# A change to a kernel

A Trainium2 kernel in Tile for eight cores. Each change is traced through the code before it is run; then its result is given, and at the end why.

## The inputs

From the reference program:

~~~python
D_MODEL = 1024
BATCH = 1
SEQ = 512
DEPTH = 2
N_MIXERS = 2
N_A = (DEPTH + 1) // 2
N_B = DEPTH // 2
HG_EXPAND = 128
HG_HEADS = D_MODEL // 128
HG_FDIM = HG_HEADS * HG_EXPAND
HG_VDIM = D_MODEL // HG_HEADS
HG_CHUNK = 64
FOX_HEAD_DIM = 64
FOX_HEADS = D_MODEL // FOX_HEAD_DIM
FOX_BLOCK = 128
D_FF = 4 * D_MODEL
N_MOD = 6
EPS = 1e-6
kernel_name = "hybrid_hgrn2_fox_adaln_block"
_drawn_inputs = setup_float32
def setup_float32(seed: int = 0) -> dict:
    key = jax.random.key(0)
    ks = jax.random.split(key, 20)
    D, F = D_MODEL, HG_FDIM
    nrm = jax.random.normal
    return {
        "x": nrm(ks[0], (BATCH, SEQ, D), jnp.float32),
        "c": nrm(ks[1], (BATCH, D), jnp.float32),
        "w_mod": nrm(ks[2], (DEPTH, D, N_MOD * D), jnp.float32) * (0.5 * D ** -0.5),
        "b_mod": nrm(ks[3], (DEPTH, N_MOD * D), jnp.float32) * 0.02,
        "norm1_w": 1.0 + 0.05 * nrm(ks[4], (DEPTH, D), jnp.float32),
        "norm2_w": 1.0 + 0.05 * nrm(ks[5], (DEPTH, D), jnp.float32),
        "hg_w_in": nrm(ks[6], (N_A, D, 2 * F + 2 * D), jnp.float32) * D ** -0.5,
        "hg_w_out": nrm(ks[7], (N_A, D, D), jnp.float32) * D ** -0.5,
        "hg_lb": 0.5 * nrm(ks[8], (DEPTH + 1, F), jnp.float32),
        "hg_gn_w": 1.0 + 0.05 * nrm(ks[9], (N_A, HG_VDIM), jnp.float32),
        "fox_w_in": nrm(ks[10], (N_B, D, 4 * D + FOX_HEADS), jnp.float32) * D ** -0.5,
        "fox_b_f": jax.random.uniform(ks[11], (N_B, FOX_HEADS), jnp.float32, 1.0, 4.0),
        "fox_qn_w": 1.0 + 0.05 * nrm(ks[12], (N_B, FOX_HEAD_DIM), jnp.float32),
        "fox_kn_w": 1.0 + 0.05 * nrm(ks[13], (N_B, FOX_HEAD_DIM), jnp.float32),
        "fox_w_out": nrm(ks[14], (N_B, D, D), jnp.float32) * D ** -0.5,
        "mlp_w1": nrm(ks[15], (DEPTH, D, D_FF), jnp.float32) * D ** -0.5,
        "mlp_w2": nrm(ks[16], (DEPTH, D_FF, D), jnp.float32) * D_FF ** -0.5,
        "final_w": 1.0 + 0.05 * nrm(ks[17], (D,), jnp.float32),
    }
def setup_float32(seed=0):
    import zlib
    import numpy as np
    out = dict(_drawn_inputs(seed))
    spreads = {}
    factors = {'norm1_w': 3.949,
     'hg_lb': 8.0,
     'hg_gn_w': 4.854,
     'fox_qn_w': 21.494,
     'fox_kn_w': 8.0,
     'norm2_w': 4.5}
    for name, (base, spread) in spreads.items():
        noise = np.random.default_rng([zlib.crc32(name.encode()), seed]).standard_normal(out[name].shape)
        drawn = base * np.exp(spread * noise) if base else spread * noise
        out[name] = __import__('jax').numpy.asarray(drawn.astype(out[name].dtype))
    for name, factor in factors.items():
        out[name] = (out[name] * factor).astype(out[name].dtype)
    return out
def setup_inputs():
    return {k: jnp.asarray(v).astype(jnp.bfloat16) for k, v in setup_float32(0).items()}
~~~

## The kernel

This version passes the check below. Parts that the changes do not touch are left out, as marked.

~~~python
import numpy as np
import concourse.bass as bass
from concourse import mybir
AF = mybir.ActivationFunctionType
ALU = mybir.AluOpType
AX = mybir.AxisListType
BF = mybir.dt.bfloat16
F32 = mybir.dt.float32
G = [list(range(8))]
R8 = ("core_a", "core_b", "hbm")
EPS = 1e-6
D, S = 1024, 512
NH = 2
N = S // NH
NB = N // 128
def input_shard_spec():
    return {
        "x": (None, None, R8),
        "c": (None, R8),
        "w_mod": (None, R8, None),
        "hg_w_out": (None, None, R8),
        "hg_lb": (None, R8),
        "fox_b_f": (None, R8),
        "fox_w_out": (None, None, R8),
        "mlp_w1": (None, None, R8),
        "mlp_w2": (None, R8, None),
    }
# ... lines 28 to 45 left out
def kernel(tc, ins, outs):
    nc = tc.nc
    from contextlib import ExitStack
    es = ExitStack()
    with es:
        cp = es.enter_context(tc.tile_pool(name="cp", bufs=1))
        wk = es.enter_context(tc.tile_pool(name="wk", bufs=2))
        pp = es.enter_context(tc.tile_pool(name="pp", bufs=1, space=bass.MemoryType.PSUM))
        ET = mybir.EngineType
        with tc.manual_schedule(engines={ET.PE, ET.Activation, ET.DVE, ET.Pool, ET.SP}):
            _body(tc, nc, ins, outs, cp, wk, pp)
def _body(tc, nc, ins, outs, cp, wk, pp):
    import ml_dtypes
    C = _consts()
    V, SC, PE, PL = nc.vector, nc.scalar, nc.tensor, nc.gpsimd
    ctr = [0]
    def nm(p):
        ctr[0] += 1
        return f"{p}_{ctr[0]}"
    def sb(shape, dt=F32, name="t"):
        return cp.tile(shape, dt, name=nm(name))
    def wt(shape, dt=F32, tag="t", bufs=2):
        return wk.tile(shape, dt, name=nm(tag), tag=tag, bufs=bufs)
    def ps(tag="mm", bufs=4, shape=(128, 512), dt=F32):
        return pp.tile(list(shape), dt, name=nm(tag), tag=tag, bufs=bufs)
    def psb():
        return ps("mm", 2)
    def psf():
        return ps("fl", 1)
    def psa():
        return ps("at", 2)
    def pss():
        return ps("sm", 1)
    def pso():
        return ps("o", 2)
    def warm(n, alloc=psf):
        p = alloc()
        for _ in range(n):
            PE.matmul(p[:], lhsT=onesb[:, 0:128], rhs=onesb[:], start=True, stop=True)
# ... lines 85 to 89 left out
    def ld(out, in_):
        nc.sync.dma_start(out=out, in_=in_)
    def gate(ap):
        V.memset(ap, 0.0)
# ... lines 94 to 107 left out
    def load_hw(i):
        sec = (1, 0, 3, 2)[i]
        ld(hw[:, :, i * 128:(i + 1) * 128], hwd[:, :, bass.ds(pid_sp * 128 + sec * 1024, 128)])
# ... lines 111 to 126 left out
    AT = sb([128, 4, 128], BF, "AT")
# ... lines 128 to 149 left out
    def open_exchanges(which, tiles, views=()):
# ... lines 151 to 162 left out
    def send(key, src, a2a=False):
        cc, dst, sem = coll["cc"], coll["dst"][key], coll["sem"][key]
        if a2a:
            inc = cc.remote_dma_broadcast_einops(dst, src, remote_sem=sem, rearrange="R p S f -> S p R f")
        else:
            inc = cc.remote_dma_broadcast_einops(dst, src, remote_sem=sem, repeat="R p f -> S p R f")
        cc.wait_inc(sem, inc, acquire=[dst])
        return dst
    def big(tag):
        return wt([128, 8, N], BF, tag, 4)
    def small():
        return wt([128, 8, NB], F32, "sse", 12)
    def quarter(key, q):
        return lambda tiles: tiles[key][:].rearrange("p r f -> p (r f)").rearrange("p (q r f) -> p q r f", q=2, r=8)[:, q]
# ... lines 177 to 191 left out
    def mod_mm(l, a, b, p=None):
        o_ = a
        if p is None:
            p = pss()
            pmod_tile[0] = p
        else:
            o_ = 0
        for m in range(a, b):
            PE.matmul(p[:, m - o_:m - o_ + 1], lhsT=wmod[l][:, m * 128:(m + 1) * 128], rhs=cact[:], start=True, stop=True)
        return p[:, 0:b - o_]
    def mod_out(p):
        mine = sb([128, p.shape[1]], F32, "mmine")
        V.tensor_copy(mine[:], p)
        return mine[:]
    def mod_recv(l, a, b, every):
        msum = sb([128, b - a], F32, "msum")
        V.tensor_reduce(msum[:], every.rearrange("p r f -> p f r"), axis=AX.X, op=ALU.add)
        V.tensor_add(mod[l][:, a:b], msum[:], bmod[l][:, a:b])
    mev = send("mod0a", mod_out(mod_mm(0, 0, 16)))
    for t in (mbrow0, mbrow1, fbrow):
        PL.memset(t[:], 0.0)
# ... lines 213 to 272 left out
    def own(dst, src, k):
        tmp = sb([128, k, 8], F32, "owntmp")
        V.tensor_mul(tmp[:], src.rearrange("p (m k) -> p m k", k=8), oneh[:].unsqueeze(1).to_broadcast([128, k, 8]))
        V.tensor_reduce(dst, tmp[:], axis=AX.X, op=ALU.add)
    def split_cols(rc, nb):
        hl = wt([128, 2, nb], BF, f"hl{nb}")
        V.tensor_copy(hl[:, 0, :], rc)
        V.tensor_sub(hl[:, 1, :], rc, hl[:, 0, :])
        return hl
    def bcast_cols(p2, hl, nb):
        for b in range(nb):
            for i in range(2):
                PE.matmul(p2[:, b * 128:(b + 1) * 128], lhsT=hl[:, i, b:b + 1].to_broadcast([128, 128]), rhs=identb, start=(i == 0), stop=(i == 1))
    def stats_0(sse, nb=NB):
        ss = wt([128, nb], F32, f"ss{nb}")
        V.tensor_reduce(ss[:], sse.rearrange("p r b -> p b r"), axis=AX.X, op=ALU.add)
        var = wt([128, nb], F32, f"var{nb}")
        V.tensor_scalar(var[:], ss[:], 1.0 / D, EPS, op0=ALU.mult, op1=ALU.add)
        r = wt([128, nb], F32, f"rs{nb}")
        PL.tensor_tensor(r[:], var[:], pwr[:, 0:nb], op=ALU.pow)
        return var, r, nb
    def stats_1(a):
        var, r, nb = a
        sd = wt([128, nb], BF, f"sd{nb}")
        V.tensor_mul(sd[:], var[:], r[:])
        return r, sd, split_cols(r[:], nb)
    def stats_a(sse, nb=NB):
        return stats_1(stats_0(sse, nb))
    def stats_act(sse, nb=NB, split=True):
        ss = wt([128, nb], F32, f"ss{nb}")
        V.tensor_reduce(ss[:], sse.rearrange("p r b -> p b r"), axis=AX.X, op=ALU.add)
        lv = wt([128, nb], F32, f"var{nb}")
        SC.activation(lv[:], ss[:], AF.Ln, bias=epscol[:], scale=1.0 / D)
        r = wt([128, nb], F32, f"rs{nb}")
        SC.activation(r[:], lv[:], AF.Exp, scale=-0.5)
        sd = wt([128, nb], BF, f"sd{nb}")
        SC.activation(sd[:], lv[:], AF.Exp, scale=0.5)
        return r, sd, split_cols(r[:], nb) if split else None
    def stats_b(a, nb=NB, alloc=pss, act=True, rb=True):
# ... lines 312 to 319 left out
        if act:
            V.tensor_copy(std_row[:], p[:, 0:nb * 128])
        r_bc = wt([128, nb * 128], F32, f"r_bc{nb}", 1 if nb == 4 else 2)
        if act and rb:
            SC.activation(r_bc[:], p2[:, 0:nb * 128], AF.Copy)
        return dict(r=r[:], std_row=std_row, r_bc=r_bc, p=p, p2=p2)
    st0 = stats_0(xsse, 4)
    mod_recv(0, 0, 16, mev)
# ... lines 328 to 330 left out
    shb = {}
    def make_sh(l, i):
        t = sb([128, 8], BF, "shb")
        V.tensor_copy(t[:], mod[l][:, 24 * i:24 * i + 8])
        shb[l, i] = t
    for k in range(8):
# ... lines 337 to 340 left out
        if k == 1:
            make_sh(0, 0)
    st0 = stats_1(st0)
    def bias_cols(sh, w, chunks, ncol, rows=True, alloc=pss, defer=False):
# ... lines 345 to 348 left out
                PE.matmul(p[0:mw, m:m + 1], lhsT=w[:, k, m * 128:m * 128 + mw], rhs=sh[:, k:k + 1], start=(k == 0), stop=(k == 7))
        if not rows:
            bf = sb([128, 4], F32, "bcolf")
            if alloc is not pss or defer:
                return bf, p
            V.tensor_copy(bf[:], p[:, 0:4])
            return bf
        bc = sb([128, 5], BF, "bcol")
        lo, hi = chunks[0], min(chunks[-1] + 1, 4)
        V.tensor_copy(bc[:, lo:hi], p[:, lo:hi])
        if chunks[-1] == 4:
            V.tensor_copy(bc[0:ncol - 512, 4:5], p[0:ncol - 512, 4:5])
        return bc
    def bias_rows(bc, r, chunks, ncol, act=False):
        p = pss()
        for m in chunks:
            if m < 4:
                PE.matmul(p[:, m * 128:(m + 1) * 128], lhsT=bc[:, m:m + 1].to_broadcast([128, 128]), rhs=identb, start=True, stop=True)
        lo, hi = chunks[0] * 128, min(chunks[-1] + 1, 4) * 128
        if act:
            SC.activation(r[0:1, lo:hi], p[0:1, lo:hi], AF.Copy)
        else:
            V.tensor_copy(r[0:1, lo:hi], p[0:1, lo:hi])
        if chunks[-1] == 4:
            mw = ncol - 512
            p = psf()
            PE.matmul(p[0:1, 0:mw], lhsT=bc[0:mw, 4:5], rhs=identb[0:mw, 0:mw], start=True, stop=True)
            SC.activation(r[0:1, 512:ncol], p[0:1, 0:mw], AF.Copy)
    def mm8(p, w, c0, cn, xa):
        for k in range(8):
            PE.matmul(p, lhsT=w[:, k, c0:c0 + cn], rhs=xa[:, k, :], start=(k == 0), stop=False)
    def r1(p, c0, cn, brow, std_row):
        PE.matmul(p, lhsT=brow[:, c0:c0 + cn], rhs=std_row[:], start=False, stop=True)
    def mm8_tok(p, w, c0, cn, xa, b):
        for k in range(8):
            PE.matmul(p, lhsT=xa[:, k, b * 128:(b + 1) * 128], rhs=w[:, k, c0:c0 + cn], start=(k == 0), stop=False)
    def r1_tok(p, c0, cn, brow, std_row, b):
        PE.matmul(p, lhsT=std_row[:, b * 128:(b + 1) * 128], rhs=brow[:, c0:c0 + cn], start=False, stop=True)
    xa = xT
    pf = psb()
    def pfk(*ks):
        for k in ks:
            PE.matmul(pf[:], lhsT=hw[:, k, 0:128], rhs=xa[:, k, :], start=(k == 0), stop=False)
    pfk(0, 1)
    bc0 = bias_cols(shb[0, 0], hw, [0, 1], 512)
    pfk(2, 3, 4, 5, 6, 7)
    st = stats_b(st0, 4)
    r_bc, std_row, r = st["r_bc"], st["std_row"], st["r"]
    bias_rows(bc0, hbrow, [0, 1], 512)
    pq = psb()
    def pqk(*ks):
        for k in ks:
            PE.matmul(pq[:], lhsT=hw[:, k, 128:256], rhs=xa[:, k, :], start=(k == 0), stop=False)
    pqk(0, 1, 2, 3)
    r1(pf[:], 0, 128, hbrow, std_row)
    zf = sb([128, S], F32, "zf4")
    for h in range(NH):
        sl = slice(h * N, (h + 1) * N)
        V.tensor_mul(zf[:, sl], pf[:, sl], r_bc[:, sl])
        SC.activation(zf[:, sl], zf[:, sl], AF.Tanh, scale=0.5)
    bc1 = bias_cols(shb[0, 0], hw, [2, 3], 512)
    pqk(4, 5, 6, 7)
    bias_rows(bc1, hbrow, [2, 3], 512)
    r1(pq[:], 128, 128, hbrow, std_row)
    T = sb([128, S], F32, "T4")
    V.tensor_scalar(T[:], zf[:], fb[:], fa[:], op0=ALU.mult, op1=ALU.add)
    KLs = [wt([128, S], BF, "KL4", 8)]
    SC.activation(KLs[0][:], zf[:], AF.Identity, bias=ka[:], scale=kb[:])
    tots = [T]
    for lev in range(1, 8):
        nt = wt([128, S >> lev], F32, f"tot{lev}", 1)
        t3 = tots[-1][:].rearrange("p (n two) -> p n two", two=2)
        PL.tensor_mul(nt[:], t3[:, :, 0], t3[:, :, 1])
        tots.append(nt)
    def tview(t, b_):
        return t[:].rearrange("p (n two b) -> p n two b", two=2, b=b_)
    def grow(src, lev, side, tag, bufs):
        b_ = 1 << (lev - 1)
        n2 = S // (2 * b_)
        t3 = tots[lev - 1][:].rearrange("p (n two) -> p n two", two=2)
        dst = wt([128, S], BF, tag, bufs)
        V.tensor_mul(tview(dst, b_)[:, :, side, :], tview(src, b_)[:, :, side, :], t3[:, :, 1 - side:2 - side].to_broadcast([128, n2, b_]))
        SC.activation(tview(dst, b_)[:, :, 1 - side, :], tview(src, b_)[:, :, 1 - side, :], AF.Copy)
        return dst
    def klev():
        lev = len(KLs)
        if lev < 8:
            KLs.append(grow(KLs[-1], lev, 0, "KL4", 8))
    klev()
    zq = wt([128, S], BF, "zq4", 1)
    V.tensor_mul(zq[:], pq[:], r_bc[:])
    tq = wt([128, S], BF, "tq4", 1)
    SC.activation(tq[:], zq[:], AF.Tanh, scale=0.5)
    klev()
    klev()
    v = sb([128, 4, 128], BF, "v4")
    pvs = []
    for i in range(2):
        pv = psa()
        for b in range(2 * i, 2 * i + 2):
            mm8_tok(pv[:, (b % 2) * 128:(b % 2 + 1) * 128], hw, 384, 128, xa, b)
            r1_tok(pv[:, (b % 2) * 128:(b % 2 + 1) * 128], 384, 128, hbrow, std_row, b)
        pvs.append(pv)
    QR = wt([128, S], BF, "QR4", 3)
    V.scalar_tensor_tensor(QR[:], tq[:], 1.0, zq[:], op0=ALU.add, op1=ALU.mult)
    q2 = wt([128, S], BF, "QR4", 3)
    V.tensor_mul(q2[:], QR[:], T[:])
    pa = [psb() for _ in range(2)]
    pmod = mod_mm(0, 16, 48)
    pcol = pmod_tile[0][:, 64:75]
    PE.matmul(pcol, lhsT=rows2[:], rhs=identb[0:11, 0:11], start=True, stop=True)
    def diag(lev, q, k):
        for g in range(16):
            blk, i = g // 4, g % 4
            o_ = (blk % 2) * 192 + lev * 32
            PE.matmul(pa[blk // 2][32 * i:32 * i + 32, o_:o_ + 32], lhsT=k[:, g * 32:(g + 1) * 32], rhs=q[:, g * 32:(g + 1) * 32], start=True, stop=True, tile_position=(0, 32 * i))
    diag(0, QR, KLs[0])
    QR = q2
    p67 = pso()
    pg = psf()
    def pgk(k):
        PE.matmul(pg[:], lhsT=hw[:, k, 256:384], rhs=xa[:, k, :], start=(k == 0), stop=False)
    for lev in range(1, 8):
        nQ = grow(QR, lev, 1, "QR4", 3)
        klev()
        KL = KLs[lev - 1]
        if lev <= 5:
            diag(lev, QR, KL)
            pgk(lev - 1)
        elif lev == 6:
            for g in range(8):
                o_ = (g // 2) * 32
                PE.matmul(p67[64 * (g % 2):64 * (g % 2) + 32, o_:o_ + 32], lhsT=KL[:, g * 64:g * 64 + 32], rhs=QR[:, g * 64 + 32:g * 64 + 64], start=True, stop=True, tile_position=(0, 64 * (g % 2)))
        else:
            for g in range(4):
                PE.matmul(p67[0:64, 128 + g * 64:192 + g * 64], lhsT=KL[:, g * 128:g * 128 + 64], rhs=QR[:, g * 128 + 64:g * 128 + 128], start=True, stop=True)
        QR = nQ
    KL = KLs[7]
    tot = tots[7]
    bl = lambda t, i: t[:, i * 128:(i + 1) * 128]
    q3 = sb([128, 128], BF, "q3")
    PL.tensor_scalar(q3[:], bl(QR, 3), tot[:, 2:3], None, op0=ALU.mult)
    k0 = sb([128, 128], BF, "k0")
    PL.tensor_scalar(k0[:], bl(KL, 0), tot[:, 1:2], None, op0=ALU.mult)
    px = pso()
    for i in range(2):
        PE.matmul(bl(px, i), lhsT=bl(KL, 2 * i), rhs=bl(QR, 2 * i + 1), start=True, stop=True)
    pgk(5)
    pgk(6)
    for i in range(2):
        SC.activation(AT[64 * i:64 * i + 32, :, 64 * i + 32:64 * i + 64], p67[64 * i:64 * i + 32, 0:128].rearrange("p (b t) -> p b t", b=4), AF.Copy)
    SC.activation(AT[0:64, :, 64:128], p67[0:64, 128:384].rearrange("p (b t) -> p b t", b=4), AF.Copy)
    x01 = sb([128, 2, 128], BF, "x01")
    def put_v(b):
        SC.activation(v[:, b, :], pvs[b // 2][:, (b % 2) * 128:(b % 2 + 1) * 128], AF.Copy, scale=r[:, b:b + 1])
    put_v(0)
    put_v(1)
    SC.activation(x01[:], px[:, 0:256].rearrange("p (i t) -> p i t", i=2), AF.Copy)
    put_v(2)
    put_v(3)
    am = sb([128, 4, 6, 32], F32, "am")
    a32 = sb([128, 4, 32], BF, "a32")
    zg = sb([128, S], BF, "zg4")
    tg = sb([128, S], BF, "tg4")
    gatet = sb([128, S], BF, "gate4")
    half = lambda t, h: t[:, h * N:(h + 1) * N]
    def fine_mask(i):
        V.tensor_mul(am[:, 2 * i:2 * i + 2, :, :], pa[i][:, 0:384].rearrange("p (b l t) -> p b l t", b=2, l=6), maskb.unsqueeze(1).to_broadcast([128, 2, 6, 32]))
    def fine_sum(i):
        with nc.allow_low_precision(reason="one level is nonzero per entry"):
            V.tensor_reduce(a32[:, 2 * i:2 * i + 2, :], am[:, 2 * i:2 * i + 2, :, :].rearrange("p b l t -> p b t l"), axis=AX.X, op=ALU.add)
    def fine_put(i):
        for j in range(4):
            sl = slice(32 * j, 32 * j + 32)
            V.tensor_copy(AT[sl, 2 * i:2 * i + 2, sl], a32[sl, 2 * i:2 * i + 2, :])
    def gate_z(h):
        V.tensor_mul(half(zg, h), half(pg, h), half(r_bc, h))
        SC.activation(half(tg, h), half(zg, h), AF.Tanh, scale=0.5)
    po = [None] * NH
    o = [None] * NH
    def out_blocks(h):
        po[h] = pso()
        for b in range(2):
            blk = 2 * h + b
            mm = [(v[:, blk, :], AT[:, blk, :])]
            if b == 1:
                mm.append((v[:, blk - 1, :], x01[:, h, :]))
            if h == 1:
                mm += [(v[:, i, :], xh[:, i, b * 128:(b + 1) * 128]) for i in range(2)]
            for i, (l_, r_) in enumerate(mm):
                PE.matmul(bl(po[h], b), lhsT=l_, rhs=r_, start=(i == 0), stop=(i == len(mm) - 1))
        sq = wt([128, N], BF, "sq")
        SC.activation(sq[:], po[h][:, 0:N], AF.Square)
        return sq
    def out_stat(sq):
        pm = pss()
        for b in range(NB):
            PE.matmul(pm[:, b:b + 1], lhsT=bl(sq, b), rhs=onesb[:, 0:1], start=True, stop=True)
        ms = wt([128, NB], F32, "oms")
        V.tensor_scalar(ms[:], pm[:, 0:NB], 1.0 / 128.0, EPS, op0=ALU.mult, op1=ALU.add)
        rso = wt([128, NB], F32, "rso")
        PL.tensor_tensor(rso[:], ms[:], pwr[:, 0:NB], op=ALU.pow)
        return rso
    def out_bc(rso):
        hl = split_cols(rso[:], NB)
        pb = psa()
        bcast_cols(pb, hl, NB)
        return pb
    def out_send0(pb):
        gg = wt([128, N], F32, "gg")
        for b in range(2):
            V.scalar_tensor_tensor(bl(gg, b), bl(pb, b), gnh[:], bl(gatet, b), op0=ALU.mult, op1=ALU.mult)
        for b in range(2):
            o2 = wt([128, 128], BF, "o2q")
            V.tensor_mul(o2[:], bl(po[0], b), bl(gg, b))
            oq[b] = send(f"o0q{b}", o2[:])
    def gate_t(h):
        V.scalar_tensor_tensor(half(gatet, h), half(tg, h), 1.0, half(zg, h), op0=ALU.add, op1=ALU.mult)
    fine_mask(0)
    fine_sum(0)
    fine_put(0)
    fine_mask(1)
    sq0 = out_blocks(0)
    ph = psa()
    for i, kk in enumerate((k0[:], bl(KL, 1))):
        for j, qq in enumerate((bl(QR, 2), q3[:])):
            PE.matmul(bl(ph, 2 * i + j), lhsT=kk, rhs=qq, start=True, stop=True)
    xh = sb([128, 2, 256], BF, "xh")
    SC.activation(xh[:], ph[:].rearrange("p (i t) -> p i t", i=2), AF.Copy)
    fine_sum(1)
    mine0 = mod_out(pmod)
    cols2 = sb([128, 11], F32, "cols2")
    V.tensor_copy(cols2[:], pcol)
    gnh = sb([128, 1], F32, "gnh")
    V.tensor_scalar(gnh[:], cols2[:, 8:9], 0.5, None, op0=ALU.mult)
    fine_put(1)
    rso0 = out_stat(sq0)
    pgk(7)
    r1(pg[:], 256, 128, hbrow, std_row)
    mev = send("mod0b", mine0)
    sq1 = out_blocks(1)
    gate_z(0)
    pmod1 = psb()
    mod_mm(1, 0, 16, pmod1)
    pb0 = out_bc(rso0)
    gate_z(1)
    gate_t(0)
    rso1 = out_stat(sq1)
    warm(3, psb)
    mod_mm(1, 16, 32, pmod1)
    out_send0(pb0)
    gate_t(1)
    warm(2, psb)
    pb1 = out_bc(rso1)
    mod_mm(1, 32, 48, pmod1)
    msum0 = sb([128, 32], F32, "msum")
    V.tensor_reduce(msum0[:], mev.rearrange("p r f -> p f r"), axis=AX.X, op=ALU.add)
    nwtmp = sb([128, 4, 8], F32, "owntmp")
    V.tensor_mul(nwtmp[:], cols[:, 96:128].rearrange("p (m k) -> p m k", k=8), oneh[:].unsqueeze(1).to_broadcast([128, 4, 8]))
    V.tensor_add(mod[0][:, 16:48], msum0[:], bmod[0][:, 16:48])
    gg1 = wt([128, N], F32, "gg")
    V.scalar_tensor_tensor(gg1[:], pb1[:, 0:N], gnh[:], half(gatet, 1), op0=ALU.mult, op1=ALU.mult)
    own_nw = sb([128, 4], F32, "own_nw")
    V.tensor_reduce(own_nw[:], nwtmp[:], axis=AX.X, op=ALU.add)
    o2 = wt([128, N], BF, "o2")
    V.tensor_mul(o2[:], po[1][:, 0:N], gg1[:])
    o[1] = send("o1", o2[:])
    modo = [sb([128, 6], F32, "modo") for _ in range(2)]
    Aown = {}
    def make_A(l, i, w):
        t = sb([128, 1], F32, "Aown")
        V.tensor_scalar(t[:], modo[l][:, 3 * i + 1:3 * i + 2], 1.0, None, op0=ALU.add)
        V.tensor_mul(t[:], t[:], w)
        Aown[l, i] = t
    own(modo[0][:], mod[0][:], 6)
    make_sh(0, 1)
    make_A(0, 1, own_nw[:, 2:3])
    kncol = cols2[:, 10:11]
    fw = wt([128, 8, 514], BF, "xf", 1)
    fwd = ins["fox_w_in"][0].rearrange("(k p) c -> p k c", p=128)
    causb = cst2[:, 0:128]
    bdb = cst2[:, 128:256]
    selb = cst2[:, 256:512].rearrange("p (h m) -> p h m", h=2)
    def load_fw(i):
        sec = (0, 1, 3, 2)[i]
        gate(fw[0:1, 0, i * 128:i * 128 + 1])
        ld(fw[:, :, i * 128:(i + 1) * 128], fwd[:, :, bass.ds(pid_sp * 128 + sec * 1024, 128)])
    w1.append(wt([128, 8, 512], BF, "hw1", 1))
    dcat = sb([128, 2, 128], BF, "dcat")
    diagfw = dcat[:, 0, :]
    gcat = sb([128, 2, 128], BF, "gcat")
    xres = {h: xown[:, h * N:(h + 1) * N] for h in range(NH)}
    xe, sse, gr2s, recvs, r2s = {}, {}, {}, {}, {}
    def sumsq(x, h, alloc=pss):
        nb = 1 if h in ("q0", "q1") else NB
        if alloc is not pss:
            yield
        sq = wt([128, nb * 128], BF, "sq" if nb == NB else "sqq")
        SC.activation(sq[:], x, AF.Square)
        yield
        p = alloc()
        for b in range(nb):
            PE.matmul(p[:, b:b + 1], lhsT=sq[:, b * 128:(b + 1) * 128], rhs=onesb[:, 0:1], start=True, stop=True)
        ssp = wt([128, nb], F32, f"ssp{nb}")
        V.tensor_copy(ssp[:], p[:, 0:nb])
        sse[h] = send(f"t{h}", ssp[:])
    def send_x(h, A, alloc=pss, act=False):
        x = xres[h]
        xa = wt([128, N], BF, "xa")
        if act:
            SC.activation(xa[:], x, AF.Copy, scale=A)
        else:
            V.tensor_scalar(xa[:], x, A, None, op0=ALU.mult)
        xe[h] = send(f"x{h}", xa[:])
        if act:
            yield
        yield from sumsq(x, h, alloc)
    def send_final(h):
        x = xa = xres[h]
        n = 128 if h in ("q0", "q1") else N
        yield
        p = pso()
        for b in range(n // 128):
            PE.matmul(p[:, b * 128:(b + 1) * 128], lhsT=xa[:, b * 128:(b + 1) * 128], rhs=diagfw, start=True, stop=True)
        xt = wt([128, n], BF, "xt" if n == N else "xtq")
        V.tensor_copy(xt[:], p[:, 0:n])
        xe[h] = send(f"x{h}", xt[:])
        yield from sumsq(x, h)
    def outproj(h, w, g, A, alloc=pso, split=False, act=False):
        p = alloc()
        for q in oq if o[h] is None else ():
            for k in range(8):
                PE.matmul(p[:, q * 128:(q + 1) * 128], lhsT=w[:, k, :], rhs=oq[q][:, k, :], start=(q == 0 and k == 0), stop=(q == 1 and k == 7))
        for k in range(8) if o[h] is not None else ():
            if split and k == 4:
                yield
            PE.matmul(p[:, 0:N], lhsT=w[:, k, :], rhs=o[h][:, k, :], start=(k == 0), stop=(k == 7))
        yield
        xn = wt([128, N], F32, "xn", 2)
        V.scalar_tensor_tensor(xn[:], p[:, 0:N], g, xres[h], op0=ALU.mult, op1=ALU.add)
        xres[h] = xn[:]
        yield from send_x(h, A, act=act)
    def mlpsum(h, A, alloc=pss):
        p = pso()
        n = 128 if h in ("q0", "q1") else N
        for k in range(8):
            PE.matmul(p[:, 0:n], lhsT=identb, rhs=recvs[h][:, k, :], start=(k == 0), stop=(k == 7))
        if alloc is not pss:
            yield
        y = wt([128, n], F32, "tf")
        V.tensor_mul(y[:], p[:, 0:n], gr2s[h])
        if alloc is not pss:
            yield
        xn = wt([128, n], F32, "xn2", 2) if A is not None else wt([128, n], BF, "xa" if n == N else "xaq")
        V.tensor_add(xn[:], y[:], xres[h])
        xres[h] = xn[:]
        if alloc is not pss:
            yield
        yield from (send_final(h) if A is None else send_x(h, A, alloc))
    def x_tokens(h):
        xb = wt([128, N], BF, "varrow")
        PL.tensor_copy(xb[:], xres[h])
        yield
        p = pso()
        for b in range(NB):
            PE.matmul(p[:, b * 256:(b + 1) * 256], lhsT=xb[:, b * 128:(b + 1) * 128], rhs=dcat[:].rearrange("p a b -> p (a b)"), start=True, stop=True)
        xT = wt([128, 512], F32, "ms", 1)
        SC.activation(xT[:], p[:], AF.Copy)
        r2s["x"] = xT[:].rearrange("p (b a f) -> p b a f", b=NB, a=2)
    def tok_sum(q, h):
        xT, r2, k_ = r2s["x"], r2s[h][:, q:q + 1], f"q{q}"
        pA, pB = pso(), psa()
        for i, p in ((1, pB), (0, pA)):
            for k in range(8):
                PE.matmul(p[:, 0:128], lhsT=recvs[k_][:, k, :], rhs=gcat[:, i, :], start=(k == 0), stop=(k == 7))
        xs = wt([128, N], F32, "zf")[:, 0:128]
        V.scalar_tensor_tensor(xs, pB[:, 0:128], r2, xT[:, q, 1, :], op0=ALU.mult, op1=ALU.add)
        sq = wt([128, N], BF, "sq")[:, 0:128]
        ssp = wt([128, 1], F32, "ssp1")
        SC.activation(sq, xs, AF.Square, accum_out=ssp[:])
        sse[k_] = send(f"t{k_}", ssp[:])
        xt = wt([128, 128], BF, "xtq")
        V.scalar_tensor_tensor(xt[:], pA[:, 0:128], r2, xT[:, q, 0, :], op0=ALU.mult, op1=ALU.add)
        xe[k_] = send(f"x{k_}", xt[:])
    bcol0 = [None]
    def mlp(h, l, brow, g, alloc, early, quarters=False, banks=None):
        xa = xe[h]
        a2 = wt([128, 4, N], BF, "a2")
        pl = [alloc() for _ in range(2)] if banks is None else {}
        st, zt = {}, {}
        def z(m):
            if m % 2 == 0:
                zt[0] = wt([128, 512], BF, "ar")
            t = zt[0][:, (m % 2) * N:(m % 2 + 1) * N]
            V.scalar_tensor_tensor(t, st["std_row"][:], (brow or bcol0[0])[:, m:m + 1], pl[m][:, 0:N], op0=ALU.mult, op1=ALU.add)
            V.scalar_tensor_tensor(a2[:, m, :], t, 0.0, t, op0=ALU.max, op1=ALU.mult)
        def zpair():
            zt[0] = wt([128, 512], BF, "ar")
            for m in range(2):
                V.scalar_tensor_tensor(zt[0][:, m * N:(m + 1) * N], st["std_row"][:], (brow or bcol0[0])[:, m:m + 1], pl[m][:, 0:N], op0=ALU.mult, op1=ALU.add)
            for m in range(2):
                t = zt[0][:, m * N:(m + 1) * N]
                V.scalar_tensor_tensor(a2[:, m, :], t, 0.0, t, op0=ALU.max, op1=ALU.mult)
        def up(m, ks=range(8)):
            if banks is not None:
                if ks[0] == 0:
                    pl[m] = banks[m]()
                for k in ks:
                    PE.matmul(pl[m][:, 0:N], lhsT=w1[l][:, k, m * 128:(m + 1) * 128], rhs=xa[:, k, :], start=(k == 0), stop=(k == 7))
                return
            for k in ks:
                PE.matmul(pl[m // 2][:, (m % 2) * N:(m % 2 + 1) * N], lhsT=w1[l][:, k, m * 128:(m + 1) * 128], rhs=xa[:, k, :], start=(k == 0 and m % 2 == 0), stop=False)
        def act(i):
            for j in range(2):
                m = 2 * i + j
                PE.matmul(pl[i][:, j * N:(j + 1) * N], lhsT=brow[:, m * 128:(m + 1) * 128], rhs=st["std_row"][:], start=False, stop=(j == 1))
            ar = wt([128, 512], BF, "ar")
            SC.activation(ar[:], pl[i][:], AF.Relu)
            V.tensor_mul(a2[:, 2 * i:2 * i + 2, :], ar[:], ar[:])
        up(0, range(4))
        yield "u0"
        if l and not quarters:
            up(0, range(4, 8))
            yield "u0"
        sta = stats_act(sse[h], split=quarters) if l else stats_0(sse[h])
        if not l or quarters:
            up(0, range(4, 8))
        yield "u0"
        if not l:
            sta = stats_1(sta)
        if early is True:
            st.update(stats_b(sta))
        up(1, range(4))
# ... lines 782 to 814 left out
        def make_gr2():
            V.scalar_tensor_tensor(gr2[:], st["r_bc"][:], g, st["r_bc"][:], op0=ALU.mult, op1=ALU.mult)
        part = wt([128, 8, N], BF, "part", 1)
        if quarters:
            tq = [slice(q * 128, (q + 1) * 128) for q in range(2)]
            pq_ = [part[:].rearrange("p r f -> p (r f)").rearrange("p (q r f) -> p q r f", q=2, r=8)[:, q] for q in range(2)]
            def down(p, q, m0, n, kk):
                for kh in (kk[:2], kk[2:]):
                    for j in range(n):
                        for k in kh:
                            PE.matmul(p[:, j * 128:(j + 1) * 128], lhsT=w2[l][:, k, (m0 + j) * 128:(m0 + j + 1) * 128], rhs=a2[:, k, tq[q]], start=(k == 0 and j == 0), stop=(k == 3 and j == n - 1))
            def dst(q, m0, n):
                return pq_[q][:, m0:m0 + n, :].rearrange("p r f -> p (r f)")
# ... lines 828 to 853 left out
        def down(p, i, kk):
            for j in range(2):
                m = 2 * i + j
                for k in kk:
                    PE.matmul(p[:, j * N:(j + 1) * N], lhsT=w2[l][:, k, m * 128:(m + 1) * 128], rhs=a2[:, k, :], start=(k == 0 and j == 0), stop=(k == 3 and j == 1))
# ... lines 859 to 888 left out
    class fox_proj:
        def __init__(s, h, brow):
            s.h, s.brow, s.xa, s.t0 = h, brow, xe[h], h * N
        def v(s, b):
            if b == 0:
                s.pv = psb()
            for k in range(8):
                PE.matmul(s.pv[:, b * 130:b * 130 + 130], lhsT=s.xa[:, k, b * 128:(b + 1) * 128], rhs=fw[:, k, 384:514], start=(b == 0 and k == 0), stop=False)
        def st0(s):
            s.st = stats_0(sse[s.h])
        def k(s, a=0, b=8):
            if a == 0:
                s.pk = [psf() if s.h else psb(), None]
            for k in range(a, b):
                PE.matmul(s.pk[0][:, 0:N], lhsT=fw[:, k, 128:256], rhs=s.xa[:, k, :], start=(k == 0), stop=False)
        def st1(s):
            s.st = stats_1(s.st)
        def st1a(s):
            var, r, nb = s.st
            s.sd = wt([128, nb], BF, f"sd{nb}")
            V.tensor_mul(s.sd[:], var[:], r[:])
        def st1b(s):
            var, r, nb = s.st
            s.hl = wt([128, 2, nb], BF, f"hl{nb}")
            V.tensor_copy(s.hl[:, 0, :], r[:])
        def st1c(s):
            var, r, nb = s.st
            V.tensor_sub(s.hl[:, 1, :], r[:], s.hl[:, 0, :])
            s.st = (r, s.sd, s.hl)
        def st2(s, part=None):
            if part in (None, 0):
                st = stats_b(s.st, alloc=pso if s.h else pss, act=part is None)
                s.r_bc, s.std_row, s.r, s.sp_, s.p2 = st["r_bc"], st["std_row"], st["r"], st["p"], st["p2"]
            if part == 1:
                V.tensor_copy(s.std_row[:], s.sp_[:, 0:N])
            if part == 2:
                SC.activation(s.r_bc[:], s.p2[:, 0:N], AF.Copy)
        def zp(s):
            for b in range(NB):
                PE.matmul(s.pv[:, b * 130:b * 130 + 130], lhsT=s.std_row[:, b * 128:(b + 1) * 128], rhs=s.brow[:, 384:514], start=False, stop=(b == NB - 1))
            s.zz = wt([128, NB, 2], F32, "zz")
        def z(s):
            s.zp()
            s.zv(0)
            s.zv(1)
            s.za()
        def var(s):
            s.varrow = wt([128, N], BF, "varrow")
            V.tensor_mul(s.varrow[:], s.std_row[:], s.std_row[:])
        def zv(s, b):
            if 1:
                V.scalar_tensor_tensor(s.zz[:, b, :], s.pv[:, b * 130 + 128:b * 130 + 130], s.r[:, b:b + 1], bfbc[:], op0=ALU.mult, op1=ALU.add)
        def za(s, i=None):
            if i != 1:
                s.az = wt([128, NB, 2], F32, "az")
                V.scalar_tensor_tensor(s.az[:], s.zz[:], -1.0, s.zz[:], op0=ALU.mult, op1=ALU.max)
            if i != 0:
                V.tensor_scalar(s.zz[:], s.zz[:], 0.0, None, op0=ALU.min)
        def q(s, a=0, b=8):
            if a == 0:
                s.pk[1] = psb() if s.h else psa()
            for k in range(a, b):
                PE.matmul(s.pk[1][:, 0:N], lhsT=fw[:, k, 0:128], rhs=s.xa[:, k, :], start=(k == 0), stop=False)
        def kb(s, i=0):
            PE.matmul(s.pk[i][:, 0:N], lhsT=s.brow[:, 128 - 128 * i:256 - 128 * i], rhs=s.std_row[:], start=False, stop=True)
        def sq(s, i):
            if i == 0:
                s.sqt = wt([128, 512], BF, "osq4", 1)
            SC.activation(s.sqt[:, i * N:(i + 1) * N], s.pk[i][:, 0:N], AF.Square)
        def ls(s, i):
            if i == 0:
                SC.activation(s.az[:], s.az[:], AF.Exp, scale=-1.0)
            else:
                SC.activation(s.az[:], s.az[:], AF.Ln, bias=1.0)
        def vf(s):
            for b in range(NB):
                SC.activation(vF[:, s.h * NB + b, :].rearrange("p (h c) -> p h c", h=2)[:, :, 0:64], s.pv[:, b * 130:b * 130 + 128].rearrange("p (h c) -> p h c", h=2), AF.Copy, scale=s.r[:, b:b + 1])
# ... lines 966 to 978 left out
        def F2(s):
            s.pF = pss()
            PE.matmul(s.pF[:, 0:4], lhsT=trif[:], rhs=s.src[:, 0:4], start=True, stop=False)
            PE.matmul(s.pF[:, 0:4], lhsT=onecol[:].to_broadcast([128, 128]), rhs=s.src[:, 4:8], start=False, stop=True)
        def g(s, a, b):
            if a == 0:
                s.pg = pso()
            for k in range(a, b):
                PE.matmul(s.pg[:, 0:N], lhsT=fw[:, k, 256:384], rhs=s.xa[:, k, :], start=(k == 0), stop=(k == 7))
        def pm(s, i):
            sl = slice(i * N, (i + 1) * N)
            PE.matmul(s.pk[i][:, N:2 * N], lhsT=bdb, rhs=s.sqt[:, sl], start=True, stop=False)
            PE.matmul(s.pk[i][:, N:2 * N], lhsT=epsmat[:], rhs=s.varrow[:], start=False, stop=True)
        def ms(s, i, j=None):
            if i == 0 and j != 1:
                s.mst = wt([128, 512], F32, "ms", 1)
            sl = slice(i * N, (i + 1) * N)
            if j != 1:
                SC.activation(s.mst[:, sl], s.pk[i][:, N:2 * N], AF.Ln)
            if j != 0:
                SC.activation(s.mst[:, sl], s.mst[:, sl], AF.Exp, scale=-0.5)
        def Fc(s):
            s.fc = wt([128, NB, 2], F32, "Fc")
            V.tensor_copy(s.fc[:], s.pF[:, 0:2 * NB].rearrange("p (b h) -> p b h", h=2))
            s.splt = splts[s.h]
            V.tensor_copy(s.splt[:, :, 0:2], s.pF[:, 0:2 * NB].rearrange("p (b h) -> p b h", h=2))
        def sp(s):
            hi, mid, lo = (s.splt[:, :, 2 * i:2 * i + 2] for i in range(3))
            res = wt([128, NB, 2], F32, "fsrc2")
            PL.tensor_sub(res[:], s.fc[:], hi)
            PL.tensor_sub(mid, s.fc[:], hi)
            PL.tensor_sub(lo, res[:], mid)
        def kn(s, i):
            sl = slice(64 * i, 64 * i + 64)
            V.scalar_tensor_tensor(kT[i][sl, s.t0:s.t0 + N], s.pk[0][sl, 0:N], kncol[sl, :], s.mst[sl, 0:N], op0=ALU.mult, op1=ALU.mult)
        def qn(s):
            qns[s.h] = wt([128, N], BF, "qn")
            V.scalar_tensor_tensor(qns[s.h][:], s.pk[1][:, 0:N], qncol[:], s.mst[:, N:2 * N], op0=ALU.mult, op1=ALU.mult)
        def nf(s):
            pF = pss()
            for b in range(NB):
                PE.matmul(pF[:, b * 128:(b + 1) * 128], lhsT=s.splt[:, b, :], rhs=identb, start=True, stop=True)
            SC.activation(nf[:, s.t0:s.t0 + N], pF[:, 0:N], AF.Copy)
        def sg0(s):
            s.zg = wt([128, N], F32, "zf")
            V.tensor_mul(s.zg[:], s.pg[:, 0:N], s.r_bc[:])
        def sge(s):
            SC.activation(s.zg[:], s.zg[:], AF.Exp, bias=nbg[:], scale=-1.0)
        def sg1(s, e=PL):
            if e is PL:
                s.sge()
            e.tensor_scalar(s.zg[:], s.zg[:], 1e15, 1.0, op0=ALU.min, op1=ALU.add)
        def sg2(s, i):
            if i == 0:
                SC.activation(s.zg[:], s.zg[:], AF.Ln)
            else:
                s.gate = wt([128, N], BF, "gate")
                SC.activation(s.gate[:], s.zg[:], AF.Exp, scale=-1.0)
        def sg1p(s):
            PL.tensor_scalar(s.zg[:], s.zg[:], 1e15, 1.0, op0=ALU.min, op1=ALU.add)
    class fox_attn:
        def __init__(s, h):
            s.h, s.qn, s.first = h, qns[h], True
            s.tiles = [[(b, 0), (b, 1)] for b in range(NB)] if h == 0 else [[(b, hd)] for b in range(NB) for hd in range(2)]
            s.S, s.X = {}, {}
            s.po = None
        def dims(s, i):
            b = s.tiles[i][0][0]
            qb = s.h * NB + b
            return len(s.tiles[i]), b, qb, (qb + 1) * 128
        def score(s, i, alloc):
            n, b, qb, L = s.dims(i)
            p = alloc()
            for j, (_, hd) in enumerate(s.tiles[i]):
                pj = p[:, j * L:(j + 1) * L]
                PE.matmul(pj, lhsT=s.qn[:, b * 128:(b + 1) * 128], rhs=kT[hd][:, 0:L], start=True, stop=False)
                PE.matmul(pj, lhsT=selb[:, hd, :], rhs=nf[:, 0:L], start=False, stop=False)
                PE.matmul(p[:, j * L + L - 128:(j + 1) * L], lhsT=identb, rhs=causb, start=False, stop=True)
            s.S[i] = p
        def mx(s, i):
            n, b, qb, L = s.dims(i)
            p = s.S[i]
            nmx = wt([128, 2], F32, "nmx", 4)
            V.tensor_reduce(nmx[:, 0:n], p[:, 0:n * L].rearrange("p (j l) -> p j l", j=n), axis=AX.X, op=ALU.max, negate=True)
            s.S[i] = (p, nmx)
        def ex(s, i):
            n, b, qb, L = s.dims(i)
            p, nmx = s.S[i]
            pr = wt([128, S], BF, "pr", 3)
            ls = wt([128, 2], F32, "ls", 4)
            for j in range(n):
                SC.activation(pr[:, j * L:(j + 1) * L], p[:, j * L:(j + 1) * L], AF.Exp, bias=nmx[:, j:j + 1], accum_out=ls[:, j:j + 1])
            s.S[i] = (pr, ls)
        def rcp(s, i):
            n, b, qb, L = s.dims(i)
            pr, ls = s.S[i]
            rl = wt([128, 2], F32, "rl", 4)
            V.reciprocal(rl[:, 0:n], ls[:, 0:n])
            s.S[i] = (pr, rl)
        def norm(s, i, rcp=True):
            if rcp:
                s.rcp(i)
            n, b, qb, L = s.dims(i)
            pr, rl = s.S[i]
            dgs = []
            for j in range(n):
                dg = wt([128, 128], BF, "dg", 4)
                V.tensor_scalar(dg[:], identb, rl[:, j:j + 1], None, op0=ALU.mult)
                dgs.append(dg)
            s.S[i] = (pr, dgs)
        def probs(s, i):
            n, b, qb, L = s.dims(i)
            pr, dgs = s.S[i]
            pt = psa()
            for j in range(n):
                for kb_ in range(qb + 1):
                    c0 = j * L + kb_ * 128
                    PE.matmul(pt[:, c0:c0 + 128], lhsT=pr[:, c0:c0 + 128], rhs=dgs[j][:], start=True, stop=True)
            s.S[i] = pt
        def pt(s, i, e=None):
            n, b, qb, L = s.dims(i)
            pT = wt([128, S], BF, "pT", 3)
            if e is V:
                V.tensor_copy(pT[:, 0:n * L], s.S[i][:, 0:n * L])
            else:
                SC.activation(pT[:, 0:n * L], s.S[i][:, 0:n * L], AF.Copy)
            s.X[i] = pT
        def outp(s, i):
            n, b, qb, L = s.dims(i)
            if s.po is None:
                s.po = pso()
            for j, (_, hd) in enumerate(s.tiles[i]):
                for kb_ in range(qb + 1):
                    c0 = j * L + kb_ * 128
                    PE.matmul(s.po[:, b * 128:(b + 1) * 128], lhsT=vF[:, kb_, 128 * hd:128 * hd + 128], rhs=s.X[i][:, c0:c0 + 128],
                              start=s.first, stop=(i == len(s.tiles) - 1 and j == n - 1 and kb_ == qb))
                    s.first = False
        def outq(s, i, alloc):
            n, b, qb, L = s.dims(i)
            s.pob = alloc()
            for j, (_, hd) in enumerate(s.tiles[i]):
                for kb_ in range(qb + 1):
                    c0 = j * L + kb_ * 128
                    PE.matmul(s.pob[:, 0:128], lhsT=vF[:, kb_, 128 * hd:128 * hd + 128], rhs=s.X[i][:, c0:c0 + 128],
                              start=(j == 0 and kb_ == 0), stop=(j == n - 1 and kb_ == qb))
        def ogq(s, i):
            og = wt([128, 128], BF, "o2q")
            V.tensor_mul(og[:], s.pob[:, 0:128], s.gate[:, i * 128:(i + 1) * 128])
            oq[i] = send(f"o0q{i}", og[:])
        def og(s):
            og = wt([128, N], BF, "o2")
            V.tensor_mul(og[:], s.po[:, 0:N], s.gate[:])
            o[s.h] = send(f"o{s.h}", og[:])
    def final(h):
        nb = 1 if h in ("q0", "q1") else NB
        ss = wt([128, nb], F32, f"ss2{nb}")
        V.tensor_reduce(ss[:], sse[h].rearrange("p r b -> p b r"), axis=AX.X, op=ALU.add)
        r = wt([128, nb], F32, f"fr{nb}")
        SC.activation(r[:], ss[:], AF.Ln, bias=epscol[:], scale=1.0 / D)
        SC.activation(r[:], r[:], AF.Exp, scale=-0.5)
        yield
        ev = xe[h].rearrange("p r (b f) -> p b r f", b=nb)
        for b in range(nb):
            if b:
                yield
            ot = ots[:, 2 + int(h[1]) if nb == 1 else b]
            if h == "q1":
                V.tensor_scalar(ot[:, 0:7, :], ev[:, b, 0:7, :], r[:, b:b + 1], None, op0=ALU.mult)
                SC.activation(ot[:, 7:8, :], ev[:, b, 7:8, :], AF.Copy, scale=r[:, b:b + 1])
            else:
                V.tensor_scalar(ot[:], ev[:, b, :, :], r[:, b:b + 1], None, op0=ALU.mult)
            t0 = (N + 128 * int(h[1]) if nb == 1 else h * N) + b * 128
            nc.sync.dma_start(out=outs[0][0, t0:t0 + 128, :], in_=ot.rearrange("p r f -> p (r f)"))
    def step(g, n=1):
        for _ in range(n):
            if next(g, 0) == 0:
                return False
        return True
    def run(g):
        while step(g):
            pass
    op = [outproj(h, ho, modo[0][:, 2:3], Aown[0, 1][:], pso) for h in range(NH)]
    A4 = [0, 1, 2, 3]
    A5 = [0, 1, 2, 3, 4]
    step(op[0])
    pbias = bias_cols(shb[0, 1], w1[0], A4, 512, False, pss, True)
    step(op[0])
    bcol0[0] = pbias[0]
    V.tensor_copy(bcol0[0][:], pbias[1][:, 0:4])
    run(op[0])
    step(op[1])
    mev1 = send("mod1", mod_out(pmod1[:, 0:48]))
    step(op[1])
    m0 = mlp(0, 0, None, modo[0][:, 5:6], psb, False, False, (pso, pso, psf, psb))
    step(m0, 2)
    run(op[1])
    load_fw(0)
    gate(fw[0:1, 0, 512:513])
    ld(fw[:, :, 512:514], fwd[:, :, bass.ds(pid_sp * 2 + 4096, 2)])
    load_fw(1)
    load_fw(2)
    load_fw(3)
    gate(w1[1][0:1, 0, 0:1])
    ld(w1[1][:], ins["mlp_w1"][1].rearrange("(k p) c -> p k c", p=128))
    open_exchanges("B", {"a0": big("exB"), "x0": big("exB"), "a1": big("exB"), "x1": big("exB"), "t0": small(), "t1": small()})
    step(m0)
    mod_recv(1, 0, 48, mev1)
    step(m0, 3)
    own(modo[1][:], mod[1][:], 6)
    qncol = sb([128, 1], F32, "qncol")
    V.tensor_scalar(qncol[:], cols2[:, 9:10], 0.125, None, op0=ALU.mult)
    trif = sb([128, 128], F32, "trif")
    V.tensor_copy(trif[:], cst2[:, 512:640])
    onecol = sb([128, 1], F32, "onecol")
    V.memset(onecol[:], 1.0)
    own_fw = sb([128, 1], F32, "own_fw")
    own(own_fw[:], cols2[:, 0:8], 1)
    V.tensor_scalar(diagfw, identb, own_fw[:], None, op0=ALU.mult)
    PL.tensor_copy(dcat[:, 1, :], identb)
    for hd in range(2):
        PL.memset(kT[hd][64 - 64 * hd:128 - 64 * hd, :], 0.0)
    PL.memset(vF[:], 0.0)
    m1 = mlp(1, 0, None, modo[0][:, 5:6], psa, True, False, (psa, psa, psb, pso))
    step(m1, 2)
    step(m0, 3)
    run(m0)
    step(m1)
    make_A(1, 0, own_nw[:, 1:2])
    make_A(1, 1, own_nw[:, 3:4])
    make_sh(1, 0)
    make_sh(1, 1)
    gate(w2[1][0:1, 0, 0:1])
    ld(w2[1][:], ins["mlp_w2"][1].rearrange("(k p) c -> p k c", p=128))
    step(m1)
    bc = bias_cols(shb[1, 0], fw, A5, 514)
    step(m1)
    bias_rows(bc, fbrow, A5, 514, True)
    V.tensor_scalar(nbg[:], bc[:, 2:3], -1.0, None, op0=ALU.mult)
    step(m1)
    s0 = mlpsum(0, Aown[1, 0][:])
    step(s0)
    step(m1, 2)
    run(s0)
    run(m1)
    SC.preload_act_table_set("natural_log_exp_and_others")
    s1 = mlpsum(1, Aown[1, 0][:], psa)
    f0 = fox_proj(0, fbrow)
    f0.v(0)
    f0.st0()
    f0.v(1)
    f0.k()
    f0.st1()
    f0.st2()
    f0.var()
    f0.g(0, 3)
    step(s1)
    f0.kb(0)
    f0.sq(0)
    f0.zp()
    f0.q(0, 4)
    f0.pm(0)
    f0.q(4, 8)
    f0.kb(1)
    step(s1)
    f0.zv(0)
    f0.zv(1)
    step(s1)
    f0.za(0)
    step(s1)
    f0.za(1)
    f0.ms(0, 0)
    f0.ls(0)
    f0.ls(1)
    f0.sq(1)
    f0.ms(0, 1)
    step(s1)
    f0.F1()
    bcol1, pbias = bias_cols(shb[1, 1], w1[1], A4, 512, False, psf)
    f0.F2()
    f0.pm(1)
    f0.vf()
    f0.ms(1)
    f0.kn(0)
    f0.Fc()
    f0.sp()
    V.tensor_copy(bcol1[:], pbias[:, 0:4])
    run(s1)
    f0.kn(1)
    f0.g(3, 8)
    f0.qn()
    f0.sg0()
    f1 = fox_proj(1, fbrow)
    f0.nf()
    f1.v(0)
    f0.sge()
    a0 = fox_attn(0)
    a0.score(0, psa)
    f1.k(0, 3)
    f1.st0()
    a0.mx(0)
    a0.ex(0)
    a0.score(1, psa)
    f1.st1a()
    f1.st1b()
    f1.st1c()
    open_exchanges("C", {"o0": big("exA"), "o1": big("exA"), "x0": big("exA"), "x1": big("exA"), "t0": small(), "t1": small()},
                   {f"o0q{q}": quarter("o0", q) for q in range(2)})
    o[0] = None
    a0.mx(1)
    a0.ex(1)
    f1.k(3, 8)
    f1.st2(0)
    f1.v(1)
    a0.norm(0)
    f0.sg1(V)
    a0.probs(0)
    f0.sg2(0)
    a0.pt(0)
    f0.sg2(1)
    a0.gate = f0.gate
    f1.st2(1)
    f1.kb(0)
    f1.sq(0)
    a0.norm(1)
    f1.var()
    f1.zp()
    f1.zv(0)
    f1.zv(1)
    a0.outq(0, pso)
    a0.ogq(0)
    f1.za()
    a0.probs(1)
    a0.pt(1)
    f1.pm(0)
    f1.ms(0, 0)
    f1.ls(0)
    f1.ms(0, 1)
    f1.ls(1)
    f1.st2(2)
    f1.q(0, 3)
    a0.outq(1, psa)
    a0.ogq(1)
    f1.F1()
    f1.q(3, 8)
    f1.kb(1)
    f1.sq(1)
    f1.F2()
    f1.pm(1)
    f1.ms(1)
    f1.kn(0)
    f1.Fc()
    f1.sp()
    for i in range(2):
        PL.tensor_scalar(gcat[:, i, :], dcat[:, i, :], modo[1][:, 5:6], None, op0=ALU.mult)
    f1.kn(1)
    op = [outproj(h, fo, modo[1][:, 2:3], Aown[1, 1][:], pso) for h in range(NH)]
    step(op[0])
    f1.nf()
    f1.g(0, 4)
    f1.qn()
    a1 = fox_attn(1)
    step(op[0])
    f1.vf()
    a1.score(0, psa)
    a1.mx(0)
    a1.ex(0)
    a1.score(1, psa)
    a1.mx(1)
    f1.g(4, 8)
    f1.sg0()
    a1.ex(1)
    f1.sge()
    f1.sg1p()
    a1.score(2, psf)
    a1.score(3, psb)
    a1.norm(0)
    a1.probs(0)
    a1.pt(0)
    a1.mx(2)
    run(op[0])
    a1.ex(2)
    a1.norm(1)
    a1.mx(3)
    a1.ex(3)
    m0 = mlp(0, 1, bcol1, modo[1][:, 5:6], psb, False, False, (psb, psb, psf, psa))
    step(m0)
    a1.probs(1)
    a1.pt(1)
    a1.outp(0)
    a1.norm(2)
    a1.norm(3)
    step(m0)
    a1.probs(2)
    a1.pt(2)
    f1.sg2(0)
    step(m0)
    step(m0)
    a1.outp(1)
    a1.probs(3)
    a1.pt(3, V)
    a1.outp(2)
    f1.sg2(1)
    a1.gate = f1.gate
    step(m0)
    a1.outp(3)
# ... lines 1384 to 1423 left out
~~~

## The check

Each version is built for the chip and then run in the instruction-level simulator with its race detector on. The run must end, and the outputs must be finite and agree with the reference within bounds. A version can fail by a data race, a semaphore race, a deadlock, NaN or inf, wrong values, a read of memory that it has not written, or a refusal by the build. The simulator fills memory that was never written with NaN and refuses most reads of bytes that still belong to an earlier tile. Tile gives a tile its slot at its first write; tiles of one tag take their slots in the order in which the code first writes them, while other ready work may be reordered; a deadlock over slots is found when the kernel is built.

## Change 1, to the kernel above

~~~diff
--- before.py
+++ after.py
@@ -521,8 +521,8 @@
         for j in range(4):
             sl = slice(32 * j, 32 * j + 32)
             V.tensor_copy(AT[sl, 2 * i:2 * i + 2, sl], a32[sl, 2 * i:2 * i + 2, :])
-    def gate_z(h):
-        V.tensor_mul(half(zg, h), half(pg, h), half(r_bc, h))
+    def gate_z(h, e=V):
+        e.tensor_mul(half(zg, h), half(pg, h), half(r_bc, h))
         SC.activation(half(tg, h), half(zg, h), AF.Tanh, scale=0.5)
     po = [None] * NH
     o = [None] * NH
@@ -569,6 +569,7 @@
     fine_put(0)
     fine_mask(1)
     sq0 = out_blocks(0)
+    mine0 = mod_out(pmod)
     ph = psa()
     for i, kk in enumerate((k0[:], bl(KL, 1))):
         for j, qq in enumerate((bl(QR, 2), q3[:])):
@@ -576,13 +577,12 @@
     xh = sb([128, 2, 256], BF, "xh")
     SC.activation(xh[:], ph[:].rearrange("p (i t) -> p i t", i=2), AF.Copy)
     fine_sum(1)
-    mine0 = mod_out(pmod)
     cols2 = sb([128, 11], F32, "cols2")
     V.tensor_copy(cols2[:], pcol)
     gnh = sb([128, 1], F32, "gnh")
-    V.tensor_scalar(gnh[:], cols2[:, 8:9], 0.5, None, op0=ALU.mult)
     fine_put(1)
     rso0 = out_stat(sq0)
+    V.tensor_scalar(gnh[:], cols2[:, 8:9], 0.5, None, op0=ALU.mult)
     pgk(7)
     r1(pg[:], 256, 128, hbrow, std_row)
     mev = send("mod0b", mine0)
@@ -591,18 +591,18 @@
     pmod1 = psb()
     mod_mm(1, 0, 16, pmod1)
     pb0 = out_bc(rso0)
-    gate_z(1)
     gate_t(0)
     rso1 = out_stat(sq1)
     warm(3, psb)
     mod_mm(1, 16, 32, pmod1)
     out_send0(pb0)
-    gate_t(1)
+    gate_z(1)
     warm(2, psb)
     pb1 = out_bc(rso1)
     mod_mm(1, 32, 48, pmod1)
     msum0 = sb([128, 32], F32, "msum")
     V.tensor_reduce(msum0[:], mev.rearrange("p r f -> p f r"), axis=AX.X, op=ALU.add)
+    gate_t(1)
     nwtmp = sb([128, 4, 8], F32, "owntmp")
     V.tensor_mul(nwtmp[:], cols[:, 96:128].rearrange("p (m k) -> p m k", k=8), oneh[:].unsqueeze(1).to_broadcast([128, 4, 8]))
     V.tensor_add(mod[0][:, 16:48], msum0[:], bmod[0][:, 16:48])
@@ -1185,6 +1185,7 @@
     mod_recv(1, 0, 48, mev1)
     step(m0, 3)
     own(modo[1][:], mod[1][:], 6)
+    make_sh(1, 0)
     qncol = sb([128, 1], F32, "qncol")
     V.tensor_scalar(qncol[:], cols2[:, 9:10], 0.125, None, op0=ALU.mult)
     trif = sb([128, 128], F32, "trif")
@@ -1205,7 +1206,6 @@
     step(m1)
     make_A(1, 0, own_nw[:, 1:2])
     make_A(1, 1, own_nw[:, 3:4])
-    make_sh(1, 0)
     make_sh(1, 1)
     gate(w2[1][0:1, 0, 0:1])
     ld(w2[1][:], ins["mlp_w2"][1].rearrange("(k p) c -> p k c", p=128))
~~~

### Trace

1. Hunks in order.
 - `gate_z(h, e=V)`: adds an engine parameter. Touches zg, tg, pg (tag "fl", 1 bank), r_bc.
 - `mine0 = mod_out(pmod)` goes from after `fine_sum(1)` to before `ph = psa()`. Touches pmod (tag "sm", 1 bank) and an "mmine" tile.
 - The `gnh` write goes from before `fine_put(1)` to after `out_stat(sq0)`. Touches cols2 and gnh.
 - `gate_z(1)` goes from before `gate_t(0)` to after `out_send0(pb0)`.
 - `gate_t(1)` goes from after `out_send0` to after the msum0 reduction. Touches gatet half 1.
 - `make_sh(1, 0)` goes up to just after `own(modo[1][:], ...)`. Touches mod[1][:, 0:8] and one [128, 8] tile.

2. Is `e` legal? Both calls, `gate_z(0)` and `gate_z(1)`, leave e at V. The multiply reads one PSUM operand (pg) and one SBUF operand (r_bc). The Trainium skill (PSUM page) allows VectorE one PSUM tensor input and denies GpSimd any; no call passes PL. Closed.

3. Is pmod complete at its earlier read? `pmod = mod_mm(0, 16, 48)` writes columns 0:32 on PE, and `pcol`, columns 64:75 of the same bank, comes next. Both precede `diag(0, ...)` in code, far ahead of the new read. The read is a traced V access, so a semaphore orders it after those matmuls. No PE write enters this bank between the new place and the old one: `out_blocks` uses "o" and `ph` uses "at". So there is neither stale data nor a bank conflict.

4. Can the "sm" slot be taken too soon? The next `pss()` in code is `pm` in `out_stat(sq0)`. Its first write needs pmod released, that is, after `mine0` and after `V.tensor_copy(cols2[:], pcol)`. On V the order is fine_mask(1), mine0, fine_sum(1), cols2, fine_put(1), ms. Both readers precede ms, which waits for pm, so no cycle arises.

5. Does mine0 delay something PE needs before pmod is done? V waits only for PE work issued before `out_blocks(0)`, and that work needs no V result after fine_mask(1). `out_blocks(0)` needs AT blocks 0 and 1, from `fine_put(0)`, already earlier on V. Closed. mmine is written under the name `mine0` before `send("mod0b", mine0)`; its tile has its own name in the bufs=1 pool.

6. Who reads gnh first? `out_send0(pb0)` does, as the scalar of `V.scalar_tensor_tensor`. The new V order is cols2, fine_put(1), ms, gnh, gate_z(0)'s multiply, the split_cols pair, gate_t(0), second ms, out_send0. The write precedes the read by several instructions, and the dependency is traced; Python binds gnh before the call. `r1(pg...)` and `send("mod0b", ...)` do not read it.

7. Does pg survive until the later `gate_z(1)`? Tag "fl" has one slot. After pg the calls use `warm(3, psb)` and `warm(2, psb)`, tag "mm", not the default psf. The printed psf users come later: the `banks` tuple of m0 and `bias_rows` with chunk 4, both after `o[1] = send(...)`. pg is closed by `r1(pg[:], ..., stop=True)` before either half is read. Only V reads the bank. Closed.

8. Do the gate halves still arrive in time? For h=0: gate_z(0), gate_t(0), then `out_send0`, which reads gatet 0:256. Unchanged. For h=1: gate_z(1) writes zg 256:512, ACT writes tg 256:512, V does split_cols for rso1 and msum0, then gate_t(1) writes gatet 256:512, then `gg1` reads `half(gatet, 1)`. Writer precedes reader at each hop.

9. Could a wait cycle form? On V: out_send0 waits for pb0, whose inputs are hl (V, earlier) and PE. gate_z(1) waits for pg, already final. ACT's tanh(1) then waits for V only. PE's `pb1` waits for split_cols, which sits after gate_z(1) and waits for nothing later. Its "at" slot is ph's, released by the xh copy. msum0 waits for mod0b from all cores; those sends precede this point in every core and depend on mine0, not on gate_t(1). Closed.

10. Does out_send0 share wt tags with the moved code? gate_z and gate_t use sb tiles only; "gg" is still written in the order gg, gg1. No slot order changes.

11. Is mod[1][:, 0:8] written before the early make_sh? `mod_recv(1, 0, 48, mev1)` writes all 48 columns on V, ahead of `own(modo[1]...)`. `make_A` writes its own tiles, so no printed line alters mod[1] between the places. The consumer, `bias_cols(shb[1, 0], fw, ...)`, comes later; make_sh(1, 1) stays. Parts of mlp are left out, but its printed arguments carry no mod[1].

12. Weighing: only V and ACT order moves, with no new bytes. The riskiest new access is the late read of pg by `gate_z(1)`, closed by `warm(3, psb)` keeping off the "fl" bank. The forecast is a pass.

Verdict before the run: it passes the check (chance of passing: 95 in 100).

### Result

The version passed the check.

## Why change 1 passed

A near version deadlocked:

~~~text
concourse.bass_interp.DeadlockException: Deadlock detected!
Tile sm_138_698 (needed by I-699, InstMatmult from kernel.py::546) is waiting for a slot of tag 'sm' of pool 'pp' (bufs=1); all of that tag's slots are held by sm_111_468.
If the tiles on a line above must be live at the same time, raise bufs= for their tag or give some of them another tag.
Core 0, ins I-700, InstMatmult from kernel.py::546 deadlocked waiting for instruction I-699, InstMatmult from kernel.py::546 to start in instruction I-700
Core 0, ins I-702, InstTensorScalarPtr from kernel.py::548 deadlocked waiting for instruction I-700, InstMatmult from kernel.py::546 to complete in instruction I-702
[cut]
~~~

From that version to this one:

~~~diff
--- before.py
+++ after.py
@@ -570,4 +570,5 @@
     fine_mask(1)
     sq0 = out_blocks(0)
+    mine0 = mod_out(pmod)
     ph = psa()
     for i, kk in enumerate((k0[:], bl(KL, 1))):
@@ -577,10 +578,9 @@
     SC.activation(xh[:], ph[:].rearrange("p (i t) -> p i t", i=2), AF.Copy)
     fine_sum(1)
-    fine_put(1)
-    rso0 = out_stat(sq0)
-    mine0 = mod_out(pmod)
     cols2 = sb([128, 11], F32, "cols2")
     V.tensor_copy(cols2[:], pcol)
     gnh = sb([128, 1], F32, "gnh")
+    fine_put(1)
+    rso0 = out_stat(sq0)
     V.tensor_scalar(gnh[:], cols2[:, 8:9], 0.5, None, op0=ALU.mult)
     pgk(7)
~~~

The place most likely to break was the "sm" slot. `pss()` gives tag "sm" one buffer, and pmod, which also carries pcol, holds it until both its readers on V have run: `mine0 = mod_out(pmod)` and `V.tensor_copy(cols2[:], pcol)`. The next "sm" tile is `pm` in `out_stat(sq0)`, whose result V turns into `ms`. In this version both readers stand before `rso0 = out_stat(sq0)`, so V frees the bank before it has to wait for `pm`.

The near version had `rso0 = out_stat(sq0)` ahead of both readers. Its message says that sm_138_698, needed by matmul I-699, lacks a slot because sm_111_468 holds it; that I-700 waits for I-699; and that I-702, a tensor-scalar instruction, waits for I-700. I-702 comes from line 548, which by the diffs' line numbers is the `ms` line of `out_stat`, and sm_111_468 is pmod's tile: counting the tiles that `nm` names after pmod, `pm` of `out_stat(sq0)` is the 27th, which fits sm_138. With V kept in the written order, the readers that would free the slot stand behind I-702, so the cycle closes.

The single buffer and the order of readers come from the code; the wait for the slot comes from the message.

On a chip. No chip run of this version is shown, and a pass in the simulator leaves that open.

The trace in hindsight. The forecast was right. Step 4 decided it: both readers precede `ms`, which the near version's deadlock confirms as the point that matters. Step 7's list of later users, "the `banks` tuple of m0 and `bias_rows` with chunk 4", is short: `bias_cols(shb[1, 1], w1[1], A4, 512, False, psf)`, `f1.k` and `a1.score(2, psf)` also take "fl"; all come later, so its conclusion stands. Step 10's "gate_z and gate_t use sb tiles only" is false: gate_z also reads pg, a PSUM tile, and r_bc, a `wt` tile of tag r_bc4 with one buffer. The printed later `stats_b` calls use nb=2, tag r_bc2, so no printed line retakes it. Step 11 leaned on mlp, partly left out. Step 12's "only V and ACT order moves" says too much: in the printed code ACT still runs the tanh of `gate_z(0)` and then that of `gate_z(1)`, with none of its own instructions passing them, so only V's order moves. The pass settles the doubts of steps 8 and 9 for the simulator.

To carry over. When a reader of a PSUM tile in a one-buffer tag is moved under a manual schedule, check that every reader of the old tile stands, on its engine, before any instruction there that waits for the tag's next tile.
